# A change to a kernel

A Trainium2 kernel in raw Bass. Each change is traced through the code before it is run; then its result is given, and at the end why.

## The inputs

From the reference program:

~~~python
D_MODEL = 1024
BATCH = 1
SEQ = 512
DEPTH = 2
DEC_BATCH = 8
DEC_SEQ = 4
PAST_LEN = 2048
PAGE_SIZE = 128
N_EVEN = (DEPTH + 1) // 2
N_ODD = DEPTH // 2
EPS = 1e-6
D_FF = ((8 * D_MODEL // 3 + 255) // 256) * 256
POOL_WIDTH = D_MODEL // 4
POOL_WINDOWS = (2, 4, 8, 16)
POOL_GROUPS = len(POOL_WINDOWS)
POOL_GDIM = POOL_WIDTH // POOL_GROUPS
POOL_BUF = max(POOL_WINDOWS) - 1
ML_HEADS = 4
ML_WIDTH = D_MODEL - POOL_WIDTH
ML_DH = ML_WIDTH // ML_HEADS
ML_CHUNK = 64
FORGET_BIAS = 3.0
EVEN_IN = POOL_WIDTH + 4 * ML_WIDTH + 2 * ML_HEADS
NSA_HEADS = 12
HEAD_DIM = 64
NSA_WIDTH = NSA_HEADS * HEAD_DIM
KV_HEADS = 2
GQ = NSA_HEADS // KV_HEADS
KV_W = KV_HEADS * HEAD_DIM
CMP_STRIDE = 16
CMP_BLOCK = 2 * CMP_STRIDE
CMP_LEAD = CMP_BLOCK // CMP_STRIDE - 1
SEL_BLOCK = 64
RATIO = SEL_BLOCK // CMP_STRIDE
SEL_TOPN = 16
WINDOW = 512
Q_BLOCK = 64
CONV_CH = D_MODEL - NSA_WIDTH
CONV_K = 3
ODD_IN = NSA_WIDTH + 6 * KV_W + 3 * NSA_HEADS + 3 * CONV_CH
~~~

The reference program's inputs, by name, type and shape:

~~~text
x_prompt: float32 [1, 512, 1024]
x_sample: float32 [8, 4, 1024]
state_pool: float32 [1, 8, 15, 256]
state_mlstm_c: float32 [1, 8, 4, 192, 192]
state_mlstm_n: float32 [1, 8, 4, 192]
state_mlstm_m: float32 [1, 8, 4]
cache_nsa_kv: float32 [1, 160, 128, 4, 2, 64]
state_win_kv: float32 [1, 8, 512, 2, 2, 64]
state_conv: float32 [1, 8, 2, 256]
page_table: int32 [8, 16]
norm_g: float32 [2, 3, 1024]
final_g: float32 [1024]
w_ffn_in: float32 [2, 2, 1024, 5632]
w_ffn_out: float32 [2, 2, 2816, 1024]
w_in_even: float32 [1, 1024, 3336]
b_gate_even: float32 [1, 8]
w_pool: float32 [1, 4, 64, 64]
pool_scale: float32 [1, 256]
w_out_even: float32 [1, 1024, 1024]
w_in_odd: float32 [1, 1024, 2340]
cmp_pos_w: float32 [1, 2, 32]
cmp_w: float32 [1, 2, 64, 64]
cmp_b: float32 [1, 2, 64]
conv_w: float32 [1, 3, 256]
w_out_odd: float32 [1, 1024, 1024]
~~~

## The kernel

This version passes the check below. Parts that the changes do not touch are left out, as marked.

~~~python
from contextlib import ExitStack
import numpy as np
import concourse.bass as bass
from concourse import mybir
F32 = mybir.dt.float32
F32R = mybir.dt.float32r
I32 = mybir.dt.int32
ALU = mybir.AluOpType
ACT = mybir.ActivationFunctionType
AX = mybir.AxisListType
ds = bass.ds
D = 1024
NK = D // 128
SEQ = 512
NB = 8
NT = 4
TS = NB * NT
T = SEQ + TS
HALF = T // 2
SPLIT = SEQ - HALF
PAST = 2048
PAGE = 128
NPG = PAST // PAGE
# ... lines 24 to 29 left out
KTILES = 5
NH = 12
HD = 64
GQ = 6
NCP = SEQ // 16 - 1
NCS = PAST // 16 - 1
NBLK = PAST // 64 + 1
# ... lines 37 to 51 left out
def make_consts():
# ... lines 53 to 97 left out
    rs = np.where(real, sl[np.minimum(g * GQ + hq, NH - 1)], 1.0)
# ... lines 99 to 110 left out
    def take(self, *shape):
        n = int(np.prod(shape))
        assert self.at + n <= self.size, (self.at, n, self.size)
        v = self.tensor[:, self.at:self.at + n]
        self.at += n
        if len(shape) == 2:
            v = v.rearrange("p (a b) -> p a b", a=shape[0])
        if len(shape) == 3:
            v = v.rearrange("p (a b c) -> p a b c", a=shape[0], b=shape[1])
        return v
# ... lines 121 to 123 left out
    def after(self, ins):
        ins.then_inc(self.sem, 1)
        self.n += 1
        self.eng.wait_ge(self.sem, self.n + self.moving)
# ... lines 128 to 135 left out
def trunk(nc, x_prompt, x_sample, state_pool, state_mlstm_c, state_mlstm_n, state_mlstm_m,
# ... lines 137 to 142 left out
    with ctx:
# ... lines 144 to 148 left out
        A_SIZE, G_SIZE = 14080, 2 * NPG * 512
# ... lines 150 to 171 left out
        ps = ctx.enter_context(nc.psum_tensor("ps", [128, 8, 512], F32))
        def const(name, rows=128):
            a, n = CAT[name]
            return cst[0:rows, a:a + n]
        ident, ones = const("ident"), const("ones")
        gain = lambda r, c: vecs[:, 8 * r + c:8 * r + c + 1]
        V_POOL, V_CONV = 56, 58
# ... lines 179 to 270 left out
        def pe_ffn(pe, f, base):
# ... lines 272 to 330 left out
            pe.sem_inc(step_done, STEPS_FFN)
# ... lines 332 to 369 left out
        def dve_ffn(dve, f, base):
# ... lines 371 to 388 left out
            for p, (k0, n) in enumerate(PASSES):
# ... lines 390 to 392 left out
                for j in range(8, n):
                    up(UP_AT[p] + j, p, 0)
                    if j == n - 2:
                        dve.wait_ge(up_free, 24 * f + 2 + k0 + n - 1)
                        dve.sem_inc(down_free, 2)
                for c in range(NK):
                    m = DOWN_AT[p] + c
                    dve.wait_ge(part_done, PART * f + m + 1)
                    dve.scalar_tensor_tensor(out=halves(x[:, c]), in0=banks(down_bank(c, p)), scalar=0.5,
                                             in1=halves(x[:, c]), op0=ALU.mult, op1=ALU.add).then_inc(down_free, 1)
# ... lines 403 to 409 left out
        def dve_add(dve, q, base, per, scale):
            with dve.Fori(0, 2) as i:
                for u in range(2):
                    dve.wait_ge(step_done, base + per * (u + 1) + i * (2 * per))
                    for c in range(2):
                        xs = x[:, ds(i * 4 + 2 * u + c, 1)].rearrange("p a (s t) -> p (a s) t", s=2)
                        add = dve.scalar_tensor_tensor(out=xs, in0=banks(4 * u + 2 * c), scalar=scale,
                                                       in1=xs, op0=ALU.mult, op1=ALU.add)
                    add.then_inc(down_free, 1)
# ... lines 419 to 427 left out
        def pool_squares(po, r):
            for c in range(1, ADDS[r] + 1):
# ... lines 430 to 432 left out
                po.tensor_tensor(sq_sum, sq[0] if c == 1 else sq_sum, sq[c % 2], ALU.add).then_inc(acc_ready, 1)
# ... lines 434 to 456 left out
        def act_norm(act, r):
# ... lines 458 to 471 left out
            act.activation(halves(rinv), banks(MEAN_BANK[r]), ACT.Sqrt, bias=const("eps")).then_inc(rms_ready, 1)
# ... lines 473 to 480 left out
        def dve_norm(dve, r):
            if r in FFN_NORM:
# ... lines 483 to 486 left out
                dve.sem_inc(up_free, 2)
                dve.sem_inc(gated_ready, 2)
# ... lines 489 to 522 left out
        def flip(pe, out, in_):
            k, m = in_.shape[0], int(np.prod(in_.shape[1:]))
            if k == 128 and m == 128:
                return pe.transpose(out, in_, ident)
            return pe.matmul(out, in_, ident[0:k, 0:k], start=True, stop=True)
        def pe_load(pe):
            pe.wait_ge(inputs_in, 80)
            flip(pe, ps[:, 7, 0:64], gain_rows[0:64, :]).then_inc(x_flipped, 1)
# ... lines 531 to 581 left out
        A, G = Arena(arena_t, A_SIZE), Arena(pages_t, G_SIZE)
# ... lines 583 to 629 left out
        ein, wp_in, n_in, zeroed, gchain = (sem(n) for n in ("ein", "wp_in", "n_in", "zeroed", "gchain"))
# ... lines 631 to 654 left out
        c_stored, waited = sem("c_stored"), sem("waited")
# ... lines 656 to 716 left out
        def pool_even(po, C):
            po.wait_ge(down_free, DOWN_BASE[1])
            po.memset(wp_bd[:, :, :], 0.0).then_inc(zeroed, 1)
# ... lines 720 to 723 left out
            po.wait_ge(zeroed, 1)
# ... lines 725 to 730 left out
            po.memset(uep[:, :, 0:15], 0.0).then_inc(zeroed, 1)
            po.wait_ge(zeroed, 2)
# ... lines 733 to 766 left out
            for t in range(4):
                po.tensor_tensor(vw[:, t, :, 0:DH], vtok[:, t].rearrange("p (h e) -> p h e", h=H4),
                                 wkcol[:, t].unsqueeze(2).broadcast_to([128, H4, DH]), ALU.mult).then_inc(vw_ready, 1)
            po.tensor_scalar(vw[:, :, :, DH], wkcol[:, 0:4], 1.0, None, ALU.mult).then_inc(vw_ready, 1)
            for hd in range(H4):
# ... lines 772 to 778 left out
                if hd == 2:
                    po.wait_ge(s_done, 3 * H4)
                    po.memset(q_all, 0.0).then_inc(zeroed, 1)
# ... lines 782 to 823 left out
        def pe_even(pe):
# ... lines 825 to 857 left out
            def flip_gates():
# ... lines 859 to 868 left out
                flip(pe, ps[0:NB, 0, 64:68], drow[0:4, 96:104]).then_inc(cols_flip, 1)
# ... lines 870 to 893 left out
            pe.sem_inc(step_done, 7)
# ... lines 895 to 1087 left out
        def act_even(act):
            act.wait_ge(gf_ready, 3)
            act.activation(g_e[0:4], g_x[0:4], ACT.Exp).then_inc(gl_ready, 1)
            act.wait_ge(gl_ready, 1)
            act.activation(g_l[0:4], g_e[0:4], ACT.Ln, bias=1.0).then_inc(gl_ready, 1)
            act_even_split(act, 2)
            act.wait_ge(epart_done, 2)
            for c in range(2):
                for s, lo, hi, at in ((0, 0, HALF, 0), (1, 0, SPLIT, HALF)):
                    act.copy(uep[:, c, 15 + at:15 + at + hi - lo], ps[:, 4 + 2 * c + s, lo:hi]).then_inc(u_ready, 1)
                last = ps[:, 5 + 2 * c, SPLIT:HALF]
                act.copy(u_last[:, c, :], last)
                act.copy(ues[:, c, :, 15:15 + NT], last.rearrange("p (b t) -> p b t", b=NB)).then_inc(u_ready, 1)
            act.sem_inc(epart_out, 1)
# ... lines 1102 to 1108 left out
            for m in range(2, EPARTS):
# ... lines 1110 to 1131 left out
                if m == 3:
                    act.wait_ge(gate_rows, 4)
                    act.activation(drow[0:4, 64:104], drow[0:4, 64:104], ACT.Exp)
                    act.activation(g_wk[0:4], g_wk[0:4], ACT.Exp).then_inc(wk_ready, 1)
            act.wait_ge(ypool_done, 1)
            for c in range(2):
                act.activation(halves(mixed[:, c]), banks(2 * c), ACT.Copy,
                               scale=vecs[:, V_POOL + c:V_POOL + c + 1]).then_inc(ypool_ready, 1)
            def weights(hd):
# ... lines 1141 to 1145 left out
                for j in range(3):
                    o, n = OFF[j]
                    act.activation(w[:, o:o + n], ps[:, 6, 128 * j + 128:SEQ], ACT.Exp, bias=acol[:, j, hd:hd + 1],
                                   scale=-1.0).then_inc(w_ready, 1)
                act.activation(w[:, 0:512], w[:, 0:512], ACT.Exp, scale=-1.0).then_inc(w_ready, 1)
            def floor(hd):
# ... lines 1152 to 1154 left out
                act.activation(em, ps[:, 5, :], ACT.Exp, scale=-1.0).then_inc(em_ready, 1)
# ... lines 1156 to 1179 left out
            act.activation(em_s, ps[:, 2, 0:384].rearrange("p (c q t) -> p c q t", c=6, q=2)[:, :, 0, :], ACT.Exp,
                           scale=-1.0).then_inc(dact_ready, 1)
            act.wait_ge(zeroed, 3)
# ... lines 1183 to 1192 left out
            act.activation(wts[0:TS], wts[0:TS], ACT.Exp, scale=-1.0).then_inc(dact_ready, 1)
# ... lines 1194 to 1203 left out
        def dve_even(dve, C):
            dve.wait_ge(epart_done, 1)
            dve.wait_ge(ein, 64)
            dve.tensor_scalar(halves(g_i[0:4]), banks(0, 4), b_i[0:4], None, ALU.add).then_inc(gf_ready, 1)
            C.after(dve.tensor_copy(halves(g_f[0:4]), ps[32:36, 0:2, 0:HALF]))
            dve.tensor_scalar(g_f[0:4], g_f[0:4], b_f[0:4], None, ALU.add).then_inc(gf_ready, 1)
# ... lines 1210 to 1219 left out
            C.after(dve.tensor_tensor_scan(g_e[0:4, 0:SEQ], one, g_f[0:4, 0:SEQ], 0.0, ALU.mult, ALU.add))
            C.after(dve.tensor_copy(bs[:, :, 0], fs[:, :, 0]))
            for t in range(1, NT):
                C.after(dve.tensor_tensor(bs[:, :, t], bs[:, :, t - 1], fs[:, :, t], ALU.add))
# ... lines 1224 to 1231 left out
            C.after(dve.tensor_tensor(m, g_e[0:4], M, ALU.add))
# ... lines 1233 to 1239 left out
            dve.tensor_tensor(g_wk[0:4, SEQ:T].rearrange("p (b t) -> p b t", b=NB), as_,
                              Ms[:, :, 3].unsqueeze(2).broadcast_to([4, NB, NT]), ALU.subtract).then_inc(gate_rows, 1)
# ... lines 1242 to 1250 left out
            for q in range(2):
                dve.tensor_scalar(wkm[:, q], wkcol[:, 4], const("round_mask")[:, q:q + 1], None, ALU.mult)
            dve.tensor_tensor(wkb[0:TS], wkcol[0:TS, 4].unsqueeze(2).broadcast_to([TS, H4, NB]),
                              const("of_batch", TS).unsqueeze(1).broadcast_to([TS, H4, NB]), ALU.mult).then_inc(cols_ready, 1)
# ... lines 1255 to 1263 left out
            late, late_s = const("late"), const("late_s", TS)
# ... lines 1265 to 1280 left out
            for hd in range(H4):
# ... lines 1282 to 1294 left out
                for i, (c, a, b, _) in enumerate(pieces(hd)):
# ... lines 1296 to 1302 left out
            dve.tensor_tensor(qna.rearrange("p c (b t) -> p c b t", b=NB), aq.rearrange("p c (b t) -> p c b t", b=NB),
                              ps[:, 2, 384:432].rearrange("p (c b) -> p c b", c=6).unsqueeze(3).broadcast_to([128, 6, NB, NT]),
# ... lines 1305 to 1307 left out
            C.after(dve.tensor_tensor(wts[0:TS], row4(0), acol[0:TS, 4].unsqueeze(2).broadcast_to([TS, H4, TS]), ALU.subtract))
            dve.tensor_tensor(wts[0:TS], wts[0:TS], late_s.unsqueeze(1).broadcast_to([TS, H4, TS]), ALU.max
# ... lines 1310 to 1321 left out
            for n in range(NB * H4):
# ... lines 1323 to 1326 left out
                dve.scalar_tensor_tensor(out=c, in0=c, scalar=dec_s[0:EC, hd, b:b + 1], in1=ps[0:EC, 3 + b % 4, 0:2 * DH],
                                         op0=ALU.mult, op1=ALU.add).then_inc(cn_ready, 1)
            dve.wait_ge(dd_done, 3)
            for hd in range(H4):
                dve.scalar_tensor_tensor(out=nS[0:NB, hd], in0=nS[0:NB, hd], scalar=dec_b[0:NB, hd:hd + 1],
                                         in1=ps[0:NB, hd // 2, DH * (hd % 2):DH * (hd % 2) + DH],
                                         op0=ALU.mult, op1=ALU.add).then_inc(ddve_ready, 1)
# ... lines 1334 to 1337 left out
            dve.sem_inc(down_free, 2)
            dve_add(dve, 1, STEP_EOUT, 1, 1.0)
        A, G = Arena(arena_t, A_SIZE), Arena(pages_t, G_SIZE)
        SEGS = [(0, 0, HALF, 0), (1, 0, SPLIT, HALF)]
        kvtok = A.take(KTILES, 6 * 128)
        ktS, ktW = A.take(T), A.take(T)
        gts = A.take(KTILES, 3 * NH)
        yconv = A.take(2, T)
        oT = A.take(GQ, T)
        qB = A.take(NB, 64)
        cmp_a = A.take(2, 9)
# ... lines 1349 to 1355 stand in the diff
        half_ring = lambda i: ring[:, i, SLOT // 2:SLOT]
        NU = 8 * GQ
        qTp = A.take(GQ, SEQ)
        mn, rsum, coef = A.take(6, 2), A.take(4, 4), A.take(4, 4)
        mc, cc = A.take(2, 8), A.take(2, 8)
        bias = ns[:, 0:4 * SEQ].rearrange("p (u g k) -> p u g k", u=2, g=2)
        sc_p = ns[:, 4 * SEQ:4 * SEQ + 512].rearrange("p (u n) -> p u n", u=2)
        prob = [ring[:, i // 4, 1024 * (i % 4):1024 * (i % 4) + 1024].rearrange("p (g k) -> p g k", g=2) for i in range(6)]
        probT = [half_ring(1)[:, 1024 * i:1024 * i + 1024].rearrange("p (g k) -> p g k", g=2) for i in range(2)]
# ... lines 1365 to 1371 stand in the diff
        pre_k = A2.take(2, 2, 128)
        hflat = h[:, :, :].rearrange("p c t -> p (c t)")
        H = Arena(hflat, NK * T)
        pT = H.take(23, 128)
        preS, kcS, vcS = H.take(2, 256), H.take(2, 128), H.take(2, 128)
        sS, sW = ns[:, 0:PAST + TS], ns[:, PAST + TS:PAST + TS + 512 + TS]
        ktc = [half_ring(0)[:, 1024 * i:1024 * i + 1024].rearrange("p (b k) -> p b k", b=2) for i in range(2)]
        pages = pages_t[:, :].rearrange("p (b g n) -> p b g n", b=2, g=NPG)
        cvp, cvs = G.take(2, 2 + SEQ), G.take(2, NB, 2 + NT)
# ... lines 1381 to 1390 left out
        pre_done, pre_ready, kc_done, kc_ready, vc_ready = (sem(n) for n in (
            "pre_done", "pre_ready", "kc_done", "kc_ready", "vc_ready"))
# ... lines 1393 to 1400 left out
        selv_in, SELV_0 = c_in[0], 32 * NB
        selk_in_b = table_keys_in
        cmp_in_b, CMP_B0 = cp_stored, 32 * H4
        selv_in_b, SELV_B0 = c_stored, 16 * NB * H4
        qP_ready = sem("qP_ready")
        scs_done, negc_ready, expc_ready, pc_ready, imp_done = (sem(n) for n in (
            "scs_done", "negc_ready", "expc_ready", "pc_ready", "imp_done"))
        tk_done, ktc_ready, sk_done, sk_ready, new_done = (sem(n) for n in (
            "tk_done", "ktc_ready", "sk_done", "sk_ready", "new_done"))
        negs_ready, exps_ready, tp_done, pTa_ready, pTv_ready = (sem(n) for n in (
            "negs_ready", "exps_ready", "tp_done", "pTa_ready", "pTv_ready"))
        pvs_done, os_ready, ot_done = sem("pvs_done"), sem("os_ready"), sem("ot_done")
# ... lines 1413 to 1436 left out
                    v = slot(n, 8, 256)
                    at = i * 512 + 256 * u
                    load(sp, n, [(v[64 * g:64 * g + 64, 0:GQ], wh[g][:, :, ds(at, 256)]) for g in range(2)], i * 2)
                    sp.dma_start(v[:, GQ:8], wo[768:D].rearrange("(k p) n -> p k n", p=128)[:, :, ds(at, 256)]
                                 ).then_inc(oconv_in[n % 2], 16)
# ... lines 1442 to 1451 stand in the diff
                    lo, hi = max(0, 16 * (c - 1)), min(128, 16 * (c - 1) + 32)
                    j = lo - 16 * (c - 1)
                    po.dma_start(cmp_a[lo:hi, kv, c:c + 1],
                                 cmp_pos_w[0, kv, j:j + hi - lo].rearrange("(j o) -> j o", o=1)).then_inc(cm_in, 16)
                for g in range(2):
                    r = slice(64 * g, 64 * g + 64)
                    po.dma_start(cmp_bd[r, kv, r], cmp_w[0, kv]).then_inc(cm_in, 16)
            for g in range(2):
                r = slice(64 * g, 64 * g + 64)
                po.dma_start(k_bias[r], cmp_b[0, 0].rearrange("(d o) -> d o", o=1)).then_inc(cm_in, 16)
                po.dma_start(v_bias[:, r], cmp_b[0, 1:2, :].broadcast_to([128, HD])).then_inc(cm_in, 16)
# ... lines 1463 to 1467 left out
            po.dma_start(kv_rows_p[0, 0].rearrange("(t p) r g d -> p t (r g d)", p=128), kvtok[:, 0:4, 0:512]).then_inc(stored, 16)
            po.dma_start(kv_rows_s[0].rearrange("b t r g d -> (b t) (r g d)"), kvtok[0:TS, 4, 0:512]).then_inc(stored, 16)
            po.dma_start(win_p[0, 0].rearrange("(t p) r g d -> p t (r g d)", p=128), kvtok[:, 0:4, 512:768]).then_inc(stored, 16)
            for b in range(NB):
                po.dma_start(win_s[0, b, 508:512].rearrange("k r g d -> k (r g d)"),
                             kvtok[NT * b:NT * b + NT, 4, 512:768]).then_inc(stored, 16)
# ... lines 1474 to 1477 left out
            for c in range(2):
                tap = lambda j: vecs[:, V_CONV + 2 * j + c:V_CONV + 2 * j + c + 1]
                y, t = yconv[:, c], cv_t
                for o, tmp, e, w in ((y[:, 0:SEQ], t[:, 0:SEQ], cvp[:, c], SEQ),
# ... lines 1482 to 1484 left out
                    for j in (1, 2):
                        C.after(po.tensor_scalar(tmp, e[..., j:j + w], tap(j), None, ALU.mult))
                        C.after(po.tensor_tensor(o, o, tmp, ALU.add))
# ... lines 1488 to 1500 left out
            for i in range(1, LAST + 1):
# ... lines 1502 to 1511 left out
                for g in range(NPG):
                    load_page(po, page[g], 1, g, 384, 512, selv_in_b)
                page = page_next
        def pool_queries(po):
            def scale(s):
# ... lines 1517 to 1521 left out
            wide = lambda a: a.unsqueeze(2).broadcast_to([128, 8, 32])
# ... lines 1523 to 1530 left out
            for w in range(NU // 2):
# ... lines 1532 to 1534 left out
                for br in range(2):
                    scale(2 * w + br)
# ... lines 1537 to 1541 left out
        def load_page(eng, page, b, g, lo, hi, landed):
            eng.dma_start(pages[:, b, g, lo:hi],
# ... lines 1544 to 1549 left out
        def load_keys(sp):
            for s, n in ((crow_stored, 32), (conv_ready, 2), (pre_ready, 1), (kc_ready, 1), (vc_ready, 1), (table_keys_in, 16)):
                sp.wait_ge(s, n)
            for b in range(2):
                for g in range(NPG):
# ... lines 1555 to 1557 left out
                    load_page(sp, page, b, g, 384, 512, selv_in)
# ... lines 1559 to 1563 left out
            for i in range(1, LAST + 1):
# ... lines 1565 to 1573 left out
                for g in range(NPG):
                    load_page(sp, page[g], 0, g, 384, 512, selv_in)
# ... lines 1576 to 1578 left out
        PAGES = 16 * 2 * NPG
        HALF_PAGES = 16 * NPG
# ... lines 1581 to 1589 left out
        def pe_odd(pe):
# ... lines 1591 to 1620 left out
            for p in range(GQ):
# ... lines 1622 to 1634 left out
                if p % 3 == 2:
                    pe.sem_inc(step_done, 1)
# ... lines 1637 to 1656 left out
            pe.wait_ge(pre_ready, 1)
            pe.matmul(ps[:, 2, 0:32], cmp_bd[:, 0], pre_p[:, 0:32], start=True, stop=True)
            pe.matmul(ps[:, 3, 0:128], pre_p[:, 32:160], cmp_bd[:, 1], start=True, stop=True).then_inc(kc_done, 1)
# ... lines 1660 to 1676 left out
        def pe_queries(pe):
            def cmp_scores(p):
                if p >= 2:
                    pe.wait_ge(o_ready, p - 1)
                for g in range(2):
                    r = slice(64 * g, 64 * g + 64)
# ... lines 1683 to 1688 left out
            def cmp_flip(p):
                pe.wait_ge(cs_pool, 2 * p + 2)
                for g in range(2):
                    mm = pe.transpose(ps[:, 6 + p % 2, 256 + 128 * g:384 + 128 * g], sc_p[:, p % 2, 128 * g:128 * g + 128], ident)
                mm.then_inc(cs_flip, 1)
            def scores(s):
# ... lines 1695 to 1698 left out
                for g in range(2):
                    r = slice(64 * g, 64 * g + 64)
# ... lines 1701 to 1703 left out
            def flips(s):
                j = s % 8 // 2
                pe.wait_ge(scaled, 2 * s + 2)
                for g in range(2):
                    if s >= 1:
                        pe.wait_ge((pt_act, pt_dve)[g], s)
                    for t in range(j + 1):
                        mm = pe.transpose(ps[:, 4 + g, 128 * t:128 * t + 128], prob[s % 6][:, g, 128 * t:128 * t + 128], ident)
                    mm.then_inc(t_done, 1)
            def weigh(s):
# ... lines 1714 to 1725 left out
                for t in range(j + 1):
                    for g in range(2):
                        mm = pe.matmul(o[64 * g:64 * g + 64], kvtok[:, t, at + 64 * g:at + 64 * g + 64],
# ... lines 1729 to 1745 left out
        def pe_compress_pair(pe, i):
            pe.wait_ge(cmp_in, PAGES + i * HALF_PAGES)
            if i > 0:
                pe.wait_ge(cmp_in_b, CMP_B0 + i * HALF_PAGES)
            for kv in range(2):
                for r in range(5):
                    at = STRIP + 1 - 8 * r
                    for j in range(4 if r < 4 else 3):
                        mm = pe.matmul(ps[32 * j:32 * j + 32, 0, 256 * kv:256 * kv + 256], band[:, kv, at:at + 32],
                                       pages[:, :, 4 * j + r, 128 * kv:128 * kv + 128], start=(r == 0),
# ... lines 1756 to 1758 left out
            for kv in range(2):
                for b in range(2):
                    mm = pe.transpose(ps[:, 1, 256 * kv + 128 * b:256 * kv + 128 * b + 128], pre_k[:, kv, b], ident)
            mm.then_inc(pre_done, 1)
        def pe_pair(pe, i, last=False):
            row = lambda b: slice(64 * b, 64 * b + 64)
            pe.wait_ge(pair_free, i + 1)
            def flip_keys(c):
                if c == 0:
                    pe.wait_ge(selk_in, PAGES + i * HALF_PAGES)
                    if i > 0:
                        pe.wait_ge(selk_in_b, i * HALF_PAGES + 16)
# ... lines 1771 to 1774 left out
                for b in range(2):
                    for t in range(4):
                        src = pages[:, b, 4 * c + t, 256:384] if c < 4 else wst_[:, b, t, 0:128]
                        mm = pe.transpose(ps[:, (0, 6)[c % 2] + b, 128 * t:128 * t + 128], src, ident)
                mm.then_inc(tk_done, 1)
            pe.wait_ge(pre_ready, i + 2)
            pe.matmul(ps[:, 2, 0:256], cmp_bd[:, 0], preS[:, 0, :], start=True, stop=True)
            for b in range(2):
                mm = pe.matmul(ps[0:NCS, 3, 128 * b:128 * b + 128], preS[:, 1, 128 * b:128 * b + NCS], cmp_bd[:, 1],
# ... lines 1784 to 1788 left out
            for b in range(2):
                mm = pe.matmul(ps[row(b), 4, 0:NCS], qP[:, b], kcS[:, b, 0:NCS], start=True, stop=True)
            mm.then_inc(scs_done, 1)
            pe.wait_ge(vc_ready, i + 2)
            for c in range(5):
# ... lines 1794 to 1798 left out
                for b in range(2):
                    mm = pe.matmul(ps[row(b), 2 + c % 2, :], qP[:, b], ktc[c % 2][:, b], start=True, stop=True)
                mm.then_inc(sk_done, 1)
            for b in range(2):
                pe.matmul(ps[row(b), 5, 0:TS], qP[:, b], ktS[:, SEQ:T], start=True, stop=True)
# ... lines 1804 to 1841 stand in the diff
                for t in range(KTILES):
                    r = tok_tile(t)
                    act.copy(kvtok[0:r, t, 384 * u:384 * u + 384], ps[0:r, (5 * u + t) % 8, 0:384]).then_inc(kv_ready, 1)
            act.wait_ge(step_done, STEP_ODD + 3)
            act.activation(gts[:, 0:4].rearrange("p t n -> p (t n)"), ps[:, 7, 0:4 * 3 * NH], ACT.Sigmoid)
            act.activation(gts[0:TS, 4], ps[0:TS, 7, 4 * 3 * NH:5 * 3 * NH], ACT.Sigmoid).then_inc(gt_ready, 1)
# ... lines 1848 to 1851 left out
                act.copy(halves(cgT[:, c]), banks(4 + 2 * c)).then_inc(cg_ready, 1)
            s = HD ** -0.5
            for p in range(GQ):
                b = 4 + 2 * (p % 2)
                act.wait_ge(q_done, p + 1)
# ... lines 1857 to 1863 stand in the diff
                            ps[r, b + 1, SPLIT:HALF].rearrange("p (b t) -> p b t", b=NB), s).then_inc(q_ready, 1)
            act.wait_ge(ktf_done, 1)
            for kt, b in ((ktS, 4), (ktW, 6)):
                act.copy(kt[:, 0:SEQ], ps[:, b, :]).then_inc(kt_ready, 1)
                act.copy(kt[:, SEQ:T], ps[:, b + 1, 0:TS]).then_inc(kt_ready, 1)
# ... lines 1869 to 1872 left out
            act.copy(pre_p[:, 32:160].rearrange("p (j n) -> p j n", j=4),
                     ps[:, 1, 32:64].unsqueeze(1).broadcast_to([128, 4, 32])).then_inc(pre_ready, 1)
# ... lines 1875 to 1879 left out
            act.activation(kcT_p, ps[:, 2, 0:32], ACT.Identity, bias=k_bias).then_inc(kc_ready, 1)
            act_queries(act)
            act_pre(act, 0)
            with act.Fori(0, NB // 2 - 1) as i:
                act_pair(act, i)
            act_pair(act, NB // 2 - 1, last=True)
        def act_queries(act):
            def exps(s):
                n = 128 * (s % 8 // 2) + 128
                for g in range(2):
                    e = prob[s % 6][:, g, 0:n]
                    act.wait_ge(score_used, 2 * s + g + 1)
                    act.activation(e, e, ACT.Exp, bias=mn[:, s % 6, g:g + 1], scale=-1.0,
                                   accum_out=rsum[:, s // 2 % 4, 2 * (s % 2) + g:2 * (s % 2) + g + 1]).then_inc(exp_ready, 1)
            for s in range(NU + 5):
# ... lines 1895 to 1904 left out
                if q < GQ:
                    act.wait_ge(cs_pool, 2 * q + 1)
                    act.activation(sc_p[:, q % 2], sc_p[:, q % 2], ACT.Exp).then_inc(cs_exp, 1)
# ... lines 1908 to 1913 left out
        def act_pre(act, i):
            act.wait_ge(sums_done, i + 1)
            act.copy(pre_k.rearrange("p a b n -> p (a b n)"), ps[:, 0, :]).then_inc(sums_ready, 1)
            act.wait_ge(pre_done, i + 2)
            act.copy(preS.rearrange("p a n -> p (a n)"), ps[:, 1, :]).then_inc(pre_ready, 1)
        def act_pair(act, i, last=False):
            act.wait_ge(kc_done, i + 2)
            act.activation(kcS.rearrange("p b n -> p (b n)"), ps[:, 2, 0:256], ACT.Identity, bias=k_bias).then_inc(kc_ready, 1)
            for c in range(5):
                act.wait_ge(tk_done, i * 5 + c + 1)
                if c >= 2:
                    act.wait_ge(sk_done, i * 5 + c - 1)
                b = (0, 6)[c % 2]
# ... lines 1927 to 1941 stand in the diff
            dve.wait_ge(cg_ready, 2)
            for c in range(2):
                for s, lo, hi, at in SEGS:
                    dve.tensor_tensor(cvp[:, c, 2 + at:2 + at + hi - lo], cgT[:, c, at:at + hi - lo],
                                      ps[:, 2 * c + s, lo:hi], ALU.mult)
                C.after(dve.tensor_tensor(cvs[:, c, :, 2:2 + NT], cgT[:, c, SEQ:T].rearrange("p (b t) -> p b t", b=NB),
                                          ps[:, 2 * c + 1, SPLIT:HALF].rearrange("p (b t) -> p b t", b=NB), ALU.mult))
                dve.tensor_copy(cv_last[:, c].rearrange("p (b j) -> p b j", b=NB), cvs[:, c, :, NT:2 + NT]).then_inc(cu_ready, 1)
            dve.wait_ge(kc_done, 1)
            dve.wait_ge(cm_in, 16 * 27)
            dve.tensor_tensor(vc_p, ps[:, 3, 0:128], v_bias, ALU.add).then_inc(vc_ready, 1)
# ... lines 1953 to 1961 stand in the diff
            dve.sem_inc(down_free, 2)
            dve_add(dve, 4, STEP_OOUT, 1, 1.0)
        def dve_queries(dve, C):
            ns_ = const("neg_slope")
            slope = lambda p, g: ns_[:, GQ * g + p:GQ * g + p + 1]
            gates = lambda t: t.rearrange("p t (g i a) -> p t g i a", g=2, i=GQ)
            def biases(p):
                for g in range(2):
                    C.after(dve.tensor_scalar(bias[:, p % 2, g], const("dist"), slope(p, g), -1.0, ALU.mult, ALU.mult))
            def scores(s):
# ... lines 1972 to 1976 left out
                for g in range(2):
                    dve.tensor_tensor_reduce(out=prob[s % 6][:, g, 0:n], in0=bias[:, p % 2, g, SEQ - n:SEQ],
                                             in1=ps[:, 2 * (s % 2) + g, 0:n], scale=1.0, scalar=3e38,
                                             op0=ALU.add, op1=ALU.min, accum_out=mn[:, s % 6, g:g + 1]
# ... lines 1981 to 1989 left out
            def cmp_max(p):
                dve.wait_ge(cs_done, 2 * p + 2)
                for g in range(2):
                    at = slice(128 * g, 128 * g + 128)
                    C.after(dve.scalar_tensor_tensor(out=sc_p[:, p % 2, at], in0=const("dist_cmp"), scalar=slope(p, g),
                                                     in1=ps[:, 6 + p % 2, at], op0=ALU.mult, op1=ALU.subtract))
                C.after(dve.tensor_reduce(mc[:, p % 2], sc_p[:, p % 2].rearrange("p (j n) -> p j n", n=32), AX.X, ALU.max))
                dve.tensor_scalar(mc[:, p % 2], mc[:, p % 2], -1e20, None, ALU.max).then_inc(cs_stats, 1)
            def cmp_coef(p):
                c = cc[:, p % 2]
                dve.wait_ge(cs_exp, p + 1)
                C.after(dve.tensor_reduce(c, sc_p[:, p % 2].rearrange("p (j n) -> p j n", n=32), AX.X, ALU.add))
# ... lines 2002 to 2025 left out
        def dve_pair(dve, C, i):
            nsr = const("neg_slope_row")
            dve.tensor_scalar(qP, qB[:, ds(i * 2, 2)], 1.0, None, ALU.mult).then_inc(qP_ready, 1)
            dve.tensor_scalar(eP[0:TS], const("row_token", TS)[:, ds(i * 128, 128)], 1.0, None, ALU.mult).then_inc(qP_ready, 1)
# ... lines 2030 to 2036 stand in the diff
            C.after(dve.tensor_reduce(mx[:, 0:1], pc, AX.X, ALU.max))
            dve.tensor_scalar(mx[:, 0:1], mx[:, 0:1], -1e20, -1.0, ALU.max, ALU.mult).then_inc(negc_ready, 1)
            def evacuate(c):
                dve.wait_ge(sk_done, i * 5 + c + 1)
                b = ps[:, 2 + c % 2, :]
                if c < 4:
                    e = dve.scalar_tensor_tensor(
                        out=sS[:, 512 * c:512 * c + 512].rearrange("p (b k) -> p b k", b=8),
                        in0=const("dist_blk").unsqueeze(1).broadcast_to([128, 8, 64]), scalar=nsr,
                        in1=b.rearrange("p (b k) -> p b k", b=8), op0=ALU.mult, op1=ALU.add)
                else:
                    e = dve.scalar_tensor_tensor(out=sW[:, 0:512], in0=const("dist_win"), scalar=nsr, in1=b,
                                                 op0=ALU.mult, op1=ALU.add)
# ... lines 2050 to 2053 left out
            C.after(dve.tensor_scalar(rs[:, 0:1], rs[:, 0:1], 1e-30, None, ALU.max))
            C.after(dve.reciprocal(rs[:, 0:1], rs[:, 0:1]))
            dve.tensor_scalar(pc, pc, rs[:, 0:1], None, ALU.mult).then_inc(pc_ready, 1)
# ... lines 2057 to 2059 left out
            dn = const("dist_new")[:, ds(i * TS, TS)]
            dve.sem_inc(waited, 1)
            for s, at, b in ((sS, PAST, 0), (sW, 512, TS)):
                C.after(dve.scalar_tensor_tensor(out=s[:, at:at + TS], in0=dn, scalar=nsr, in1=ps[:, 5, b:b + TS],
                                                 op0=ALU.mult, op1=ALU.add))
# ... lines 2065 to 2080 stand in the diff
                dve.sem_inc(waited, 1)
                C.after(dve.match_replace(dst, top8, src, -3e38))
# ... lines 2083 to 2100 stand in the diff
                                             op0=ALU.mult, op1=ALU.add))
            dve.scalar_tensor_tensor(out=o_s, in0=ps[:, 6, 256:384], scalar=gs[:, 2:3], in1=o_s,
                                     op0=ALU.mult, op1=ALU.add).then_inc(os_ready, 1)
            dve.wait_ge(ot_done, i + 1)
            for b in range(2):
# ... lines 2106 to 2110 left out
            dve.sem_inc(pair_free, 1)
# ... lines 2112 to 2123 left out
        def _(po):
# ... lines 2125 to 2129 left out
            po.sem_inc(scratch_stored, 1)
# ... lines 2131 to 2134 left out
            po.sem_inc(scratch_stored, 1)
# ... lines 2136 to 2195 left out
def kernel(**inputs):
# ... lines 2197 to 2206 left out
    for i, shape in enumerate(_OUTS):
# ... lines 2208 to 2211 left out
~~~

## The check

Each version is built for the chip and then run in the instruction-level simulator with its race detector on. The run must end, and the outputs must be finite and agree with the reference within bounds. A version can fail by a data race, a semaphore race, a deadlock, NaN or inf, wrong values, a read of memory that it has not written, or a refusal by the build. The simulator fills memory that was never written with NaN and refuses most reads of bytes that still belong to an earlier tile.

## Change 1, to the kernel above

~~~diff
--- before.py
+++ after.py
@@ -1349,7 +1349,7 @@
         cmp_bd = A.take(2, 128)
         k_bias, v_bias = A.take(1), A.take(128)
         kcT_p, vc_p = A.take(32), A.take(128)
-        imp, score, score2, top8 = A.take(132), A.take(NBLK), A.take(NBLK), A.take(8)
+        score, score2, top8 = A.take(NBLK), A.take(NBLK), A.take(8)
         blk_add = A.take(NBLK)
         mx, rs, gs = A.take(3), A.take(3), A.take(3)
         A_TAIL = A.at
@@ -1365,7 +1365,8 @@
         ptC = h[:, 0, 0:512].rearrange("p (u n) -> p u n", u=2)
         A2 = Arena(arena_t, A_SIZE)
         A2.at = A_TAIL
-        qP, eP, g36, pcS = A2.take(2, 64), A2.take(128), A2.take(NH, 3), A2.take(128)
+        qP, eP, g36, pcS = A2.take(2, 64), A2.take(128), A2.take(NH, 3), A2.take(4 * NBLK)
+        mx_s, rs_s = A2.take(2), A2.take(4)
         o_s = A2.take(128)
         STRIP = 32
         band = A2.take(2, STRIP + 9 + STRIP)
@@ -1442,10 +1443,10 @@
         oconv_in = [sem("oconv_in_0"), sem("oconv_in_1")]
         def pool_odd(po, C):
             po.wait_ge(h_ready, NK * 5)
-            for z in (cmp_a[:, :, :], cmp_bd[:, :, :], qB[:, :, :], imp[:, :], cvp[:, :, 0:2]):
+            for z in (cmp_a[:, :, :], cmp_bd[:, :, :], qB[:, :, :], cvp[:, :, 0:2]):
                 mz = po.memset(z, 0.0)
                 mz.then_inc(zeroed, 1)
-            po.wait_ge(zeroed, 8)
+            po.wait_ge(zeroed, 7)
             n = 0
             for kv in range(2):
                 for c in range(9):
@@ -1804,38 +1805,51 @@
                 pe.matmul(ps[row(b), 5, TS:2 * TS], qP[:, b], ktW[:, SEQ:T], start=True, stop=True)
             pe.matmul(ps[:, 5, 64:64 + 3 * NH], eP[0:TS, :], gts[0:TS, 4, :], start=True, stop=True).then_inc(new_done, 1)
             pe.wait_ge(pc_ready, i + 1)
-            pe.matmul(ps[:, 4, 128:128 + NCS], const("same_query"), pcS[:, 0:NCS], start=True, stop=True).then_inc(imp_done, 1)
+            pe.matmul(ps[:, 7, 0:4 * NBLK], const("same_query"), pcS, start=True, stop=True).then_inc(imp_done, 1)
             if not last:
                 pe_compress_pair(pe, i + 1)
-                pe.wait_ge(pre_ready, i + 3)
-            pe.wait_ge(exps_ready, i * 2 + 2)
-            for t in range(16):
-                pe.transpose(ps[:, t // 4, 128 * (t % 4):128 * (t % 4) + 128], sS[:, 128 * t:128 * t + 128], ident)
+            pe.wait_ge(exps_ready, i * 5 + 1)
             for t in range(4):
                 pe.transpose(ps[:, 4, 128 * t:128 * t + 128], sW[:, 128 * t:128 * t + 128], ident)
-            flip(pe, ps[0:TS, 5, 128:256], sS[:, PAST:PAST + TS])
-            flip(pe, ps[0:TS, 5, 256:384], sW[:, 512:512 + TS])
-            flip(pe, ps[0:NCS, 5, 0:128], pcS[:, 0:NCS]).then_inc(tp_done, 1)
-            pe.wait_ge(pTa_ready, i * 3 + 3)
-            pe.wait_ge(pTv_ready, i * 4 + 4)
-            pe.wait_ge(selv_in, SELV_0 + PAGES + i * HALF_PAGES)
-            if i > 0:
-                pe.wait_ge(selv_in_b, SELV_B0 + i * HALF_PAGES)
+            flip(pe, ps[0:NCS, 5, 0:128], pcS[:, 1:1 + NCS])
+            flip(pe, ps[0:TS, 5, 256:384], sW[:, 512:512 + TS]).then_inc(tp_done, 1)
+            if not last:
+                pe.wait_ge(pre_ready, i + 3)
+            for c in range(4):
+                pe.wait_ge(exps_ready, i * 5 + c + 2)
+                for t in range(4):
+                    mm = pe.transpose(ps[:, c, 128 * t:128 * t + 128], sS[:, 512 * c + 128 * t:512 * c + 128 * t + 128], ident)
+                if c == 3:
+                    mm = flip(pe, ps[0:TS, 7, 128:256], sS[:, PAST:PAST + TS])
+                mm.then_inc(tp_done, 1)
+            pe.wait_ge(pTv_ready, i * 6 + 3)
+            pe_pair_values(pe, i)
+            pe.wait_ge(os_ready, i + 1)
+            pe.transpose(ps[:, 7, 0:128], o_s[:, :], ident).then_inc(ot_done, 1)
+        def pe_pair_values(pe, i):
+            row = lambda b: slice(64 * b, 64 * b + 64)
             for b in range(2):
                 pe.matmul(ps[row(b), 6, 0:128], pT[0:NCS, 20, row(b)], vcS[0:NCS, b], start=True, stop=True)
-            for t in range(17):
-                for b in range(2):
-                    lhs, rhs = (pT[:, t, row(b)], pages[:, b, t, 384:512]) if t < 16 else \
-                        (pT[0:TS, 21, row(b)], kvtok[0:TS, 4, 384:512])
-                    pe.matmul(ps[row(b), 6, 128:256], lhs, rhs, start=(t == 0), stop=(t == 16))
             for t in range(5):
                 for b in range(2):
                     lhs, rhs = (pT[:, 16 + t, row(b)], wst_[:, b, t, 128:256]) if t < 4 else \
                         (pT[0:TS, 22, row(b)], kvtok[0:TS, 4, 640:768])
-                    mm = pe.matmul(ps[row(b), 6, 256:384], lhs, rhs, start=(t == 0), stop=(t == 4))
+                    pe.matmul(ps[row(b), 6, 256:384], lhs, rhs, start=(t == 0), stop=(t == 4))
+            pe.wait_ge(selv_in, SELV_0 + PAGES + i * HALF_PAGES)
+            if i > 0:
+                pe.wait_ge(selv_in_b, SELV_B0 + i * HALF_PAGES)
+            for t in range(17):
+                if t in (0, 4):
+                    pe.wait_ge(pTv_ready, i * 6 + 4 + t // 4)
+                if t in (8, 12):
+                    pe.wait_ge(pTa_ready, i * 2 + t // 4 - 1)
+                if t == 16:
+                    pe.wait_ge(pTv_ready, i * 6 + 6)
+                for b in range(2):
+                    lhs, rhs = (pT[:, t, row(b)], pages[:, b, t, 384:512]) if t < 16 else \
+                        (pT[0:TS, 21, row(b)], kvtok[0:TS, 4, 384:512])
+                    mm = pe.matmul(ps[row(b), 6, 128:256], lhs, rhs, start=(t == 0), stop=(t == 16))
             mm.then_inc(pvs_done, 1)
-            pe.wait_ge(os_ready, i + 1)
-            pe.transpose(ps[:, 7, 0:128], o_s[:, :], ident).then_inc(ot_done, 1)
         def act_odd(act):
             for u in range(2):
                 act.wait_ge(step_done, STEP_ODD + u + 1)
@@ -1857,7 +1871,7 @@
                 act.mul(qTp[:, p, 0:HALF], ps[:, b, 0:HALF], -s).then_inc(q_ready, 1)
                 act.mul(qTp[:, p, HALF:SEQ], ps[:, b + 1, 0:SPLIT], -s).then_inc(q_ready, 1)
                 if p == 0:
-                    act.wait_ge(zeroed, 8)
+                    act.wait_ge(zeroed, 7)
                 for g in range(2):
                     r = slice(64 * g, 64 * g + 64)
                     act.mul(qB[r, :, 32 * g + 4 * p:32 * g + 4 * p + NT],
@@ -1927,15 +1941,18 @@
                 act.copy(ktc[c % 2], ps[:, b:b + 2, :]).then_inc(ktc_ready, 1)
                 if c == 1:
                     act.wait_ge(negc_ready, i + 1)
-                    act.activation(pcS[:, 0:NCS], pcS[:, 0:NCS], ACT.Exp, bias=mx[:, 0:1],
+                    act.activation(pcS[:, 1:1 + NCS], pcS[:, 1:1 + NCS], ACT.Exp, bias=mx[:, 0:1],
                                    accum_out=rs[:, 0:1]).then_inc(expc_ready, 1)
-            for k, (s, m) in enumerate(((sW, 2), (sS, 1))):
-                act.wait_ge(negs_ready, i * 2 + k + 1)
-                act.activation(s, s, ACT.Exp, bias=mx[:, m:m + 1], accum_out=rs[:, m:m + 1]).then_inc(exps_ready, 1)
-                if k == 0 and not last:
-                    act_pre(act, i + 1)
-            act.wait_ge(tp_done, i + 1)
-            for b in range(3):
+            act.wait_ge(negs_ready, i * 2 + 1)
+            act.activation(sW, sW, ACT.Exp, bias=mx[:, 2:3], accum_out=rs[:, 2:3]).then_inc(exps_ready, 1)
+            if not last:
+                act_pre(act, i + 1)
+            act.wait_ge(negs_ready, i * 2 + 2)
+            for c in range(4):
+                e = sS[:, 512 * c:512 * c + 512 + (TS if c == 3 else 0)]
+                act.activation(e, e, ACT.Exp, bias=mx[:, 1:2], accum_out=rs_s[:, c:c + 1]).then_inc(exps_ready, 1)
+            for b in range(2, 4):
+                act.wait_ge(tp_done, i * 5 + b + 2)
                 act.copy(pT[:, 4 * b:4 * b + 4].rearrange("p t q -> p (t q)"), ps[:, b, :]).then_inc(pTa_ready, 1)
         def dve_odd(dve, C):
             dve.wait_ge(step_done, STEP_ODD + 4)
@@ -1953,9 +1970,12 @@
             dve_queries(dve, C)
             dve.wait_ge(o_ready, GQ)
             C.after(dve.memset(band, 0.0))
+            C.after(dve.memset(pcS, 0.0))
+            C.after(dve.memset(pcS[:, 0:1], 1e30))
+            C.after(dve.memset(pcS[:, NCS + 1:NCS + 2], 1e30))
             C.after(dve.tensor_copy(band[:, :, STRIP:STRIP + 9], cmp_a))
             dve.sem_inc(pair_free, 1)
-            per = 28
+            per = 26
             with dve.Fori(0, NB // 2) as i:
                 C.loop(i, per, lambda: dve_pair(dve, C, i))
             C.skip(per * (NB // 2 - 1))
@@ -2030,7 +2050,7 @@
             dve.wait_ge(kc_done, i + 2)
             dve.tensor_tensor(vcS[0:NCS], ps[0:NCS, 3, 0:256].rearrange("p (b n) -> p b n", b=2),
                               v_bias[0:NCS].unsqueeze(1).broadcast_to([NCS, 2, 128]), ALU.add).then_inc(vc_ready, 1)
-            pc = pcS[:, 0:NCS]
+            pc = pcS[:, 1:1 + NCS]
             dve.wait_ge(scs_done, i + 1)
             C.after(dve.scalar_tensor_tensor(out=pc, in0=const("dist_cmp_s")[:, 0:NCS], scalar=nsr, in1=ps[:, 4, 0:NCS],
                                              op0=ALU.mult, op1=ALU.add))
@@ -2065,16 +2085,14 @@
             C.after(dve.tensor_tensor(g36, ps[:, 5, 64:64 + 3 * NH].rearrange("p (h c) -> p h c", c=3),
                                       const("row_head").unsqueeze(2).broadcast_to([128, NH, 3]), ALU.mult))
             C.after(dve.tensor_reduce(gs, g36.rearrange("p h c -> p c h"), AX.X, ALU.add))
+            C.after(dve.tensor_reduce(mx_s[:, 1:2], sS[:, PAST:PAST + TS], AX.X, ALU.max))
             dve.wait_ge(sk_ready, i * 5 + 5)
             C.after(dve.tensor_reduce(mx[:, 2:3], sW, AX.X, ALU.max))
             dve.tensor_scalar(mx[:, 2:3], mx[:, 2:3], -1.0, None, ALU.mult).then_inc(negs_ready, 1)
             dve.wait_ge(imp_done, i + 1)
-            C.after(dve.tensor_copy(imp[:, 1:1 + NCS], ps[:, 4, 128:128 + NCS]))
-            four = imp.rearrange("p (b r) -> p b r", r=4)
-            C.after(dve.tensor_reduce(score[:, 0:NBLK - 1], four[:, 0:NBLK - 1], AX.X, ALU.add))
+            four = ps[:, 7, 0:4 * NBLK].rearrange("p (b r) -> p b r", r=4)
+            C.after(dve.tensor_reduce(score, four, AX.X, ALU.add))
             C.after(dve.tensor_tensor(score[:, 0:NBLK - 1], score[:, 0:NBLK - 1], four[:, 1:NBLK, 0], ALU.add))
-            C.after(dve.memset(score[:, 0:1], 1e30))
-            C.after(dve.memset(score[:, NBLK - 2:NBLK], 1e30))
             for src, dst in ((score, score2), (score2, score)):
                 dve.sem_inc(waited, 1)
                 C.after(dve.max(top8, src))
@@ -2083,18 +2101,25 @@
             C.after(dve.tensor_scalar(score2, score, -1e38, -1e30, ALU.is_gt, ALU.mult))
             C.after(dve.tensor_tensor(blk_add, score2, const("blk_base"), ALU.add))
             sb_ = sS[:, 0:PAST].rearrange("p (b k) -> p b k", k=64)
-            C.after(dve.tensor_tensor(sb_, sb_, blk_add[:, 0:NBLK - 1].unsqueeze(2).broadcast_to([128, NBLK - 1, 64]), ALU.add))
-            C.after(dve.tensor_reduce(mx[:, 1:2], sS, AX.X, ALU.max))
-            dve.tensor_scalar(mx[:, 1:2], mx[:, 1:2], -1.0, None, ALU.mult).then_inc(negs_ready, 1)
-            dve.wait_ge(exps_ready, i * 2 + 2)
+            dve.sem_inc(waited, 1)
+            C.after(dve.tensor_tensor_reduce(out=sb_, in0=sb_,
+                                             in1=blk_add[:, 0:NBLK - 1].unsqueeze(2).broadcast_to([128, NBLK - 1, 64]),
+                                             scale=1.0, scalar=-3e38, op0=ALU.add, op1=ALU.max, accum_out=mx_s[:, 0:1]))
+            dve.tensor_scalar(mx[:, 1:2], mx_s[:, 0:1], mx_s[:, 1:2], -1.0, ALU.max, ALU.mult).then_inc(negs_ready, 1)
+            dve.wait_ge(tp_done, i * 5 + 1)
+            dve.tensor_copy(pT[:, 16:20].rearrange("p t q -> p (t q)"), ps[:, 4, :]).then_inc(pTv_ready, 1)
+            dve.tensor_copy(pT[0:NCS, 20], ps[0:NCS, 5, 0:128]).then_inc(pTv_ready, 1)
+            dve.tensor_copy(pT[0:TS, 22], ps[0:TS, 5, 256:384]).then_inc(pTv_ready, 1)
+            for c in range(2):
+                dve.wait_ge(tp_done, i * 5 + c + 2)
+                dve.tensor_copy(pT[:, 4 * c:4 * c + 4].rearrange("p t q -> p (t q)"), ps[:, c, :]).then_inc(pTv_ready, 1)
+            dve.wait_ge(tp_done, i * 5 + 5)
+            dve.tensor_copy(pT[0:TS, 21], ps[0:TS, 7, 128:256]).then_inc(pTv_ready, 1)
+            dve.wait_ge(exps_ready, i * 5 + 5)
+            C.after(dve.tensor_reduce(rs[:, 1:2], rs_s, AX.X, ALU.add))
             C.after(dve.tensor_scalar(rs[:, 1:3], rs[:, 1:3], 1e-30, None, ALU.max))
             C.after(dve.reciprocal(rs[:, 1:3], rs[:, 1:3]))
             C.after(dve.tensor_tensor(gs[:, 1:3], gs[:, 1:3], rs[:, 1:3], ALU.mult))
-            dve.wait_ge(tp_done, i + 1)
-            dve.tensor_copy(pT[:, 12:16].rearrange("p t q -> p (t q)"), ps[:, 3, :]).then_inc(pTv_ready, 1)
-            dve.tensor_copy(pT[:, 16:20].rearrange("p t q -> p (t q)"), ps[:, 4, :]).then_inc(pTv_ready, 1)
-            dve.tensor_copy(pT[0:NCS, 20], ps[0:NCS, 5, 0:128]).then_inc(pTv_ready, 1)
-            dve.tensor_copy(pT[0:TS, 21:23].rearrange("p t q -> p (t q)"), ps[0:TS, 5, 128:384]).then_inc(pTv_ready, 1)
             dve.wait_ge(pvs_done, i + 1)
             C.after(dve.tensor_scalar(o_s, ps[:, 6, 0:128], gs[:, 0:1], None, ALU.mult))
             C.after(dve.scalar_tensor_tensor(out=o_s, in0=ps[:, 6, 128:256], scalar=gs[:, 1:2], in1=o_s,
~~~

### Trace

1. Hunks in order.
- `imp` leaves arena A. Later A names shift down by 132.
- `pcS` grows to 4*NBLK = 132 in A2, and `mx_s` (2) and `rs_s` (4) are new.
- `pool_odd` drops one memset, and the `zeroed` target goes from 8 to 7.
- PE: the importance product moves to bank 7 at 0:132. Transposes are split with five `tp_done` per pair, and the values move to `pe_pair_values` with six `pTv_ready` and two `pTa_ready`.
- ACT: the `zeroed` wait becomes 7, `pcS` is offset by 1, the `sS` exponential is cut in four (five `exps_ready` per pair), and `pT` copies cover banks 2 and 3.
- DVE: `pcS` is seeded, `per` goes from 28 to 26, scores are read from bank 7, a fused add with max is used, and the `pT` copies are reordered.

2. `zeroed`. The even phase contributes 3 (`wp_bd`, `uep`, `q_all`; ACT waits for 3). The odd loop now has four memsets, so 3 + 4 = 7. Both printed waits say 7. Left-out lines could name the semaphore, but no printed one still asks for 8.

3. Chain count. `dve_pair` loses five `C.after` calls: the `imp` copy, two score memsets, the `sb_` add and the `mx` reduce. It gains three: the `mx_s[:, 1:2]` reduce, the fused instruction and the `rs_s` reduce. 28 - 5 + 3 = 26, which equals `per`. `C.skip(per * 3)` follows the same number, so the semaphore targets stay right.

4. Space and aliasing. The A2 names after A_TAIL are 128 + 128 + 36 + 132 + 2 + 4 + 128 + 146 + 512 = 1216 elements. `qTp` starts at the same A_TAIL and takes 3072, so they all lie over `qTp`. Could the `pcS` memset hit `qTp` while PE still reads it? It follows `dve.wait_ge(o_ready, GQ)` and `C.after(dve.memset(band, 0.0))`. `band` is in the same old `qTp` area. The last outputs depend on the last scores, and matmuls complete in program order, so every `qTp` reader has ended. A shrinks, so there is no overflow.

5. Seeded columns. NCS = 127. The memset gives zero to 0..131, then 1e30 to column 0 and column 128. The probabilities are 1..127, the layout `imp` had. Block b sums columns 4b..4b+3, then adds column 4b+4.
- Block 0 holds column 0, so it is forced.
- Block 30 has 120..123 plus 124, with no seed.
- Block 31 has 124..127 plus 128, so it is forced.
- Block 32 has 128..131, so it is forced.
The old forced set was 0, 31 and 32. The product with `same_query` multiplies the seeds by a handful of rows, well under 3e38, and each column is separate, so other scores are not polluted. ACT and the normalisation write only `pcS[:, 1:1 + NCS]`, so the seeds survive every pair. How `same_query` treats padding rows is left out. Zeros there would only change the choice in rows carrying no real query, and the values stay finite.

6. Equal maxima: blocks 0, 31 and 32 have about equal huge scores. The old code also had three equal 1e30 values through `max` and `match_replace`, with -1e38 still separating replaced ones. The selection still has 16 blocks.

7. Bank 7. Its earlier tenant is key chunk 3, in banks 6 and 7. The last key product needs the fifth `ktc_ready`, so ACT's copy is finished. DVE reads `four` after `imp_done`. The later `flip(pe, ps[0:TS, 7, 128:256], ...)` overlaps columns 128..131. Is DVE's read finished? PE waits for `exps_ready` i*5+5, ACT waited for `negs_ready` i*2+2, and that increment follows both chained score reads. The overwrite is ordered. The `o_s` transpose into 0:128 waits for `os_ready`, which comes after DVE copied `pT[0:TS, 21]`.

8. Banks 4 and 5 are written after `exps_ready` i*5+1. DVE's reads of the new scores and of gate columns 64:100 are chained before the first `negs_ready`, and the compressed scores in bank 4 were read before `pc_ready`. Banks 0 and 1 in a pair that is not last are guarded by `pre_ready` i+3, which comes after both ACT copies. Banks 2 and 3 were evacuated before `sk_ready` i*5+5.

9. `tp_done` for i = 0: 1 is the window and compressed flips, 2 is bank 0, 3 bank 1, 4 bank 2, 5 bank 3 plus the bank 7 flip. DVE waits 1, 2, 3, 5. ACT's b = 2, 3 waits 4, 5. For i = 3 the base is 15 and targets run 16 to 20. Each copy waits for its own bank while PE fills another, so no two engines meet in one bank.

10. `pTv_ready` for i = 0: three for tiles 16..19, 20 and 22, then 4 for tiles 0..3, 5 for 4..7, and 6 for 21. PE waits 3, then t = 0 waits 4, t = 4 waits 5 and t = 16 waits 6. `pTa_ready`: t = 8 gives 8//4 - 1 = 1 and t = 12 gives 2. For i = 2 the bases are 12 and 4, and all agree.

11. Accumulation in bank 6. The compressed product is single, the window group closes at t = 4, and then the selected group opens. Per row half the groups follow one another. `row(0)` and `row(1)` fill different quadrants, so by the Trainium skill's PSUM page a start flag clears bits only in the quadrants written. Finished window data keeps its bytes. `pvs_done` sits on the very last matmul, and PE completes matmuls in order, so it covers all groups.

12. Deadlock check. PE's next compression waits for ACT's `act_pre`, which follows the window exponential, which needs `negs_ready` i*2+1. DVE gives that before waiting for `imp_done`. PE issued `imp_done` earlier anyway. DVE then waits for `tp_done` i*5+1, needing only `exps_ready` i*5+1 and the compression. No cycle appears. Whether left-out loader lines count `tp_done` or `exps_ready` cannot be seen.

13. Exponential pieces: 512, 512, 512 and 544 columns, the last taking the 32 new tokens. Each accumulates to its own `rs_s` column, and DVE sums after `exps_ready` i*5+5. `rs[:, 2:3]` is older still. `sS` is next overwritten only after `pvs_done`.

14. The fused instruction has equal shapes [128, 32, 64], SBUF operands, add then max, and start -3e38, the same form as the existing add/min use but with one more free dimension. `mx_s[:, 1:2]` holds the maximum of columns 2048:2080, which the block mask never touched before either. The scalar instruction takes max of both, then times -1, after the chained wait. Its pointer scalar is [128, 1] fp32, which is legal.

15. Reuse of `pT`: DVE's writes for pair i+1 follow `pvs_done` i+1. ACT's follow a `tp_done` that PE raises after its old value matmuls. Both are ordered.

16. Weighing: no fault follows from the printed lines. The riskiest access is the bank 7 overwrite of columns 128..131, closed by `pe.wait_ge(exps_ready, i * 5 + c + 2)` through the second `negs_ready`. Remaining doubt rests on the three-dimensional fused reduce and on unseen waits. The forecast is a pass.

Verdict before the run: it passes the check (chance of passing: 83 in 100).

### Result

The version passed the check. It also gave the right result on a Trainium2 chip.

## Why change 1 passed

A near version failed with a data race:

~~~text
PsumBankConflict: PSUM bank conflict (core 0): PE WRITE(ps) and the earlier DVE READ(ps) both use PSUM bank 5, partitions 0-31, and nothing orders them: the earlier instruction is DVE instruction #1171 and engine PE is only synchronized with DVE instructions through #1168.
Prior Instruction I-21659 : DVE TensorCopy out=[dt.float32@h_set+2816:[[4352, 32], [1, 128]]] in=[dt.float32@ps_set+2816:[[4096, 32], [1, 128]]]  update:S[pTv_ready]++1
[cut]
~~~

From that version to this one:

~~~diff
--- before.py
+++ after.py
@@ -1821,5 +1821,5 @@
                     mm = pe.transpose(ps[:, c, 128 * t:128 * t + 128], sS[:, 512 * c + 128 * t:512 * c + 128 * t + 128], ident)
                 if c == 3:
-                    mm = flip(pe, ps[0:TS, 5, 128:256], sS[:, PAST:PAST + TS])
+                    mm = flip(pe, ps[0:TS, 7, 128:256], sS[:, PAST:PAST + TS])
                 mm.then_inc(tp_done, 1)
             pe.wait_ge(pTv_ready, i * 6 + 3)
@@ -2115,5 +2115,5 @@
                 dve.tensor_copy(pT[:, 4 * c:4 * c + 4].rearrange("p t q -> p (t q)"), ps[:, c, :]).then_inc(pTv_ready, 1)
             dve.wait_ge(tp_done, i * 5 + 5)
-            dve.tensor_copy(pT[0:TS, 21], ps[0:TS, 5, 128:256]).then_inc(pTv_ready, 1)
+            dve.tensor_copy(pT[0:TS, 21], ps[0:TS, 7, 128:256]).then_inc(pTv_ready, 1)
             dve.wait_ge(exps_ready, i * 5 + 5)
             C.after(dve.tensor_reduce(rs[:, 1:2], rs_s, AX.X, ALU.add))
~~~

The tightest place is PE's flip of the new-token weights, issued while DVE empties banks 4 and 5. `flip(pe, ps[0:TS, 7, 128:256], sS[:, PAST:PAST + TS])` puts it in bank 7. DVE's last bank 7 reads, those of `four`, precede the second `negs_ready`. ACT waits for that before the four `sS` exponentials, and PE waits for the last of these, `exps_ready` i*5+5. DVE's copy out of bank 7 then waits for `tp_done` i*5+5.

The near version aimed the flip at bank 5, columns 128:256. The message's earlier read has output offset 2816 = 22*128 and input offset 2816 = 5*512 + 256. It is `dve.tensor_copy(pT[0:TS, 22], ps[0:TS, 5, 256:384])`, DVE #1171. PE was synchronized only through #1168, likely the `negs_ready` `tensor_scalar`, three instructions before it. PE reaches `pTv_ready` i*6+3 only after the flip. The columns are disjoint, but the rule is by bank and quadrant: the message names bank 5, partitions 0-31, and the Trainium skill's PSUM page states the same rule. That page says such an overlap raises an error on silicon; the near version on a chip is not run.

The trace in hindsight. The forecast was right. Steps 7 and 9 decided it: 7 orders the bank 7 overwrite through `exps_ready` and the second `negs_ready`, and 9 has PE filling other banks while DVE and ACT copy. The trace did not single out the bank 5 copies of tiles 20 and 22 as the reason for using bank 7; step 9 covers them only in general.

The counts hold: 7 for `zeroed`, 26 for `per`, 1216 elements, five `tp_done`, six `pTv_ready`, 2080 columns.

Step 5 on `same_query`, step 7 on the wait for the fifth `ktc_ready`, and step 12 on the loaders rested on left-out lines. The pass settles these for the check, along with the three-dimensional fused reduce; the chip run gave the right result too.

To carry over. When transposes are split so that copies out of PSUM run beside later PE writes, list for each later write every copy not yet waited for in the same bank and quadrant, even at disjoint columns, and name the semaphore that orders the two.
